# Ordering of the Pool engine's instructions around the block-diagonal B operand

A Trainium2 kernel in raw Bass, reviewed for correctness before it was run.

## The reference

~~~python
import math
import jax, jax.numpy as jnp
from jax import lax
import numpy as np
D_MODEL = 1024
BATCH = 1
SEQ = 128
DEPTH = 1
DEC_BATCH = 1
DEC_SEQ = 512
PAST_LEN = 128
GRID_W = 64
D_SSM = D_MODEL // 2
SSM_CH = 16
N_SSM_GROUPS = D_SSM // SSM_CH
SSM_STATE = 64
D_CONV = D_MODEL // 2
CONV_HEADS = 8
CONV_WIDTH = 3
D_MIX = D_SSM + D_CONV
D_IN = D_SSM + 3 * D_CONV
N_MOD = 6
PEER_HEADS = 8
PEER_NKEYS = 128
PEER_TOPK = 16
PEER_DQ = D_MODEL // 4
N_EXPERTS = PEER_NKEYS ** 2
TOKEN_BLOCK = 128
EPS = 1e-6
kernel_name = "hybrid_s5_shortconv_peer_diffusion_step"
def rmsnorm(x, g):
    xf = x.astype(jnp.float32)
    y = xf * lax.rsqrt(jnp.mean(xf * xf, axis=-1, keepdims=True) + EPS)
    return (y * g.astype(jnp.float32)).astype(x.dtype)
def _combine(left, right):
    a1, b1 = left
    a2, b2 = right
    return a1 * a2, a2 * b1 + b2
def s5_scan(u, h0, lam_re, lam_im, log_dt, b_re, b_im, c_re, c_im, reverse):
    f32 = jnp.float32
    lam = lax.complex(lam_re.astype(f32), lam_im.astype(f32))
    dt = jnp.exp(log_dt.astype(f32))[:, None]
    a_bar = jnp.exp(lam * dt)
    b_mat = lax.complex(b_re.astype(f32), b_im.astype(f32))
    b_bar = ((a_bar - 1.0) / lam)[..., None] * b_mat
    c_mat = lax.complex(c_re.astype(f32), c_im.astype(f32))
    bu = jnp.einsum("gnp,blgp->blgn", b_bar, u.astype(f32).astype(jnp.complex64))
    a = jnp.broadcast_to(a_bar, bu.shape)
    a_cum, h = lax.associative_scan(_combine, (a, bu), reverse=reverse, axis=1)
    h = h + a_cum * h0[:, None]
    y = jnp.einsum("gpn,blgn->blgp", c_mat, h).real
    h_last = h[:, 0] if reverse else h[:, -1]
    return y, h_last
def ssm_mixer(u, h0_f, h0_b, p):
    bn, seq_len, _ = u.shape
    ug = u.reshape(bn, seq_len, N_SSM_GROUPS, SSM_CH)
    y_f, h_f = s5_scan(ug, h0_f, p["lam_re"][0], p["lam_im"][0], p["log_dt"][0], p["b_re"][0], p["b_im"][0],
                       p["c_re"][0], p["c_im"][0], reverse=False)
    y_b, h_b = s5_scan(ug, h0_b, p["lam_re"][1], p["lam_im"][1], p["log_dt"][1], p["b_re"][1], p["b_im"][1],
                       p["c_re"][1], p["c_im"][1], reverse=True)
    y = (y_f + y_b).reshape(bn, seq_len, D_SSM) + p["d_skip"].astype(jnp.float32) * u.astype(jnp.float32)
    g = jax.nn.gelu(y)
    out = g * jax.nn.sigmoid(g @ p["w_glu"].astype(jnp.float32) + p["b_glu"].astype(jnp.float32))
    return out.astype(u.dtype), h_f, h_b
def short_conv(v, w, b, rows):
    bn, seq_len, ch = v.shape
    width = seq_len // rows
    vg = v.reshape(bn, rows, width, ch)
    vp = jnp.pad(vg, ((0, 0), (0, 0), (CONV_WIDTH // 2, CONV_WIDTH // 2), (0, 0)))
    y = sum(w[k] * vp[:, :, k:k + width] for k in range(CONV_WIDTH)) + b
    return y.reshape(bn, seq_len, ch)
def token_mixer(h, h0_f, h0_b, rows, p):
    bn, seq_len, _ = h.shape
    z = h @ p["w_in"]
    u, cb, cc, ch = jnp.split(z, [D_SSM, D_SSM + D_CONV, D_SSM + 2 * D_CONV], axis=-1)
    y_ssm, h_f, h_b = ssm_mixer(u, h0_f, h0_b, p)
    y_conv = cb * short_conv(cc * ch, p["conv_w"], p["conv_b"], rows)
    g = p["out_norm_g"]
    y_ssm = rmsnorm(y_ssm, g[:D_SSM])
    hd = D_CONV // CONV_HEADS
    y_conv = rmsnorm(y_conv.reshape(bn, seq_len, CONV_HEADS, hd), g[D_SSM:].reshape(CONV_HEADS, hd))
    y = jnp.concatenate([y_ssm, y_conv.reshape(bn, seq_len, D_CONV)], axis=-1)
    return y @ p["w_out"], h_f, h_b
def peer(h, w_query, sub_keys, expert_u, expert_v):
    bn, seq_len, d = h.shape
    xs = h.reshape(-1, TOKEN_BLOCK, d)
    sk = sub_keys.astype(jnp.float32)
    def block(xb):
        q = (xb @ w_query).astype(jnp.float32).reshape(TOKEN_BLOCK, PEER_HEADS, 2, PEER_DQ // 2)
        s = jnp.einsum("thse,sne->thsn", q, sk)
        s1, i1 = lax.top_k(s[:, :, 0], PEER_TOPK)
        s2, i2 = lax.top_k(s[:, :, 1], PEER_TOPK)
        cand = (s1[..., :, None] + s2[..., None, :]).reshape(TOKEN_BLOCK, PEER_HEADS, PEER_TOPK * PEER_TOPK)
        cidx = (i1[..., :, None] * PEER_NKEYS + i2[..., None, :]).reshape(TOKEN_BLOCK, PEER_HEADS, PEER_TOPK * PEER_TOPK)
        top, pos = lax.top_k(cand, PEER_TOPK)
        idx = jnp.take_along_axis(cidx, pos, axis=-1)
        gate = jax.nn.softmax(top, axis=-1)
        hid = jnp.einsum("thkd,td->thk", expert_u[idx], xb).astype(jnp.float32)
        act = (jax.nn.gelu(hid) * gate).astype(xb.dtype)
        return jnp.einsum("thk,thkd->td", act, expert_v[idx])
    return lax.map(block, xs).reshape(bn, seq_len, d)
def modulation(cond, w_mod, b_mod):
    m = jax.nn.silu(cond.astype(jnp.float32)) @ w_mod.astype(jnp.float32) + b_mod.astype(jnp.float32)
    return jnp.split(m, N_MOD, axis=-1)
def layer(x, cond, h0_f, h0_b, rows, p):
    sh1, sc1, g1, sh2, sc2, g2 = [m.astype(x.dtype) for m in modulation(cond, p["w_mod"], p["b_mod"])]
    h = rmsnorm(x, p["norm1_g"]) * (1 + sc1) + sh1
    y, h_f, h_b = token_mixer(h, h0_f, h0_b, rows, p)
    x = x + g1 * y
    h = rmsnorm(x, p["norm2_g"]) * (1 + sc2) + sh2
    x = x + g2 * peer(h, p["w_query"], p["sub_keys"], p["expert_u"], p["expert_v"])
    return x, h_f, h_b
def setup_inputs(seed: int = 0) -> dict:
    key = jax.random.key(seed)
    ks = jax.random.split(key, 32)
    f32 = jnp.float32
    def nrm(k, shape, scale):
        return scale * jax.random.normal(k, shape, f32)
    g_shape = (DEPTH, 2, N_SSM_GROUPS, SSM_STATE)
    n_idx = jnp.arange(SSM_STATE, dtype=f32)
    return {
        "x_prompt": nrm(ks[0], (BATCH, SEQ, D_MODEL), 1.0),
        "x_sample": nrm(ks[1], (DEC_BATCH, DEC_SEQ, D_MODEL), 1.0),
        "state_ssm_re": nrm(ks[2], (DEC_BATCH, DEPTH, 2, N_SSM_GROUPS, SSM_STATE), 0.1),
        "state_ssm_im": nrm(ks[3], (DEC_BATCH, DEPTH, 2, N_SSM_GROUPS, SSM_STATE), 0.1),
        "c": nrm(ks[4], (DEC_BATCH, D_MODEL), 1.0),
        "c_ctx": nrm(ks[5], (D_MODEL,), 1.0),
        "w_mod": nrm(ks[6], (DEPTH, D_MODEL, N_MOD * D_MODEL), 0.5 * D_MODEL ** -0.5),
        "b_mod": nrm(ks[7], (DEPTH, N_MOD * D_MODEL), 0.02),
        "norm1_g": 1.0 + nrm(ks[8], (DEPTH, D_MODEL), 0.05),
        "norm2_g": 1.0 + nrm(ks[9], (DEPTH, D_MODEL), 0.05),
        "w_in": nrm(ks[10], (DEPTH, D_MODEL, D_IN), D_MODEL ** -0.5),
        "lam_re": -0.5 + nrm(ks[11], g_shape, 0.01),
        "lam_im": math.pi * n_idx + nrm(ks[12], g_shape, 0.01),
        "log_dt": jax.random.uniform(ks[13], (DEPTH, 2, N_SSM_GROUPS), f32, math.log(1e-3), math.log(1e-1)),
        "b_re": nrm(ks[14], (DEPTH, 2, N_SSM_GROUPS, SSM_STATE, SSM_CH), (2 * SSM_CH) ** -0.5),
        "b_im": nrm(ks[15], (DEPTH, 2, N_SSM_GROUPS, SSM_STATE, SSM_CH), (2 * SSM_CH) ** -0.5),
        "c_re": nrm(ks[16], (DEPTH, 2, N_SSM_GROUPS, SSM_CH, SSM_STATE), (2 * SSM_STATE) ** -0.5),
        "c_im": nrm(ks[17], (DEPTH, 2, N_SSM_GROUPS, SSM_CH, SSM_STATE), (2 * SSM_STATE) ** -0.5),
        "d_skip": nrm(ks[18], (DEPTH, D_SSM), 1.0),
        "w_glu": nrm(ks[19], (DEPTH, D_SSM, D_SSM), D_SSM ** -0.5),
        "b_glu": nrm(ks[20], (DEPTH, D_SSM), 0.02),
        "conv_w": nrm(ks[21], (DEPTH, CONV_WIDTH, D_CONV), 0.5),
        "conv_b": nrm(ks[22], (DEPTH, D_CONV), 0.02),
        "out_norm_g": 1.0 + nrm(ks[23], (DEPTH, D_MIX), 0.05),
        "w_out": nrm(ks[24], (DEPTH, D_MIX, D_MODEL), D_MIX ** -0.5),
        "w_query": nrm(ks[25], (DEPTH, D_MODEL, PEER_HEADS * PEER_DQ), D_MODEL ** -0.5),
        "sub_keys": nrm(ks[26], (DEPTH, 2, PEER_NKEYS, PEER_DQ // 2), (PEER_DQ // 2) ** -0.5),
        "expert_u": nrm(ks[27], (DEPTH, N_EXPERTS, D_MODEL), D_MODEL ** -0.5),
        "expert_v": nrm(ks[28], (DEPTH, N_EXPERTS, D_MODEL), 0.5),
        "final_norm_g": 1.0 + nrm(ks[29], (D_MODEL,), 0.05),
    }
def reference(x_prompt, x_sample, state_ssm_re, state_ssm_im, c, c_ctx, w_mod, b_mod, norm1_g, norm2_g, w_in,
              lam_re, lam_im, log_dt, b_re, b_im, c_re, c_im, d_skip, w_glu, b_glu, conv_w, conv_b,
              out_norm_g, w_out, w_query, sub_keys, expert_u, expert_v, final_norm_g):
    f32 = jnp.float32
    rows = x_sample.shape[1] // GRID_W
    xp, xs = x_prompt, x_sample
    zero_state = jnp.zeros((x_prompt.shape[0], N_SSM_GROUPS, SSM_STATE), jnp.complex64)
    ctx_states = []
    for l in range(DEPTH):
        p = {
            "w_mod": w_mod[l], "b_mod": b_mod[l], "norm1_g": norm1_g[l], "norm2_g": norm2_g[l],
            "w_in": w_in[l], "lam_re": lam_re[l], "lam_im": lam_im[l], "log_dt": log_dt[l],
            "b_re": b_re[l], "b_im": b_im[l], "c_re": c_re[l], "c_im": c_im[l], "d_skip": d_skip[l],
            "w_glu": w_glu[l], "b_glu": b_glu[l], "conv_w": conv_w[l], "conv_b": conv_b[l],
            "out_norm_g": out_norm_g[l], "w_out": w_out[l], "w_query": w_query[l], "sub_keys": sub_keys[l],
            "expert_u": expert_u[l], "expert_v": expert_v[l],
        }
        xp, h_f, h_b = layer(xp, c_ctx[None, None, :], zero_state, zero_state, 1, p)
        ctx_states.append(jnp.stack([h_f, h_b], axis=1))
        h0_f = lax.complex(state_ssm_re[:, l, 0].astype(f32), state_ssm_im[:, l, 0].astype(f32))
        h0_b = lax.complex(state_ssm_re[:, l, 1].astype(f32), state_ssm_im[:, l, 1].astype(f32))
        xs, _, _ = layer(xs, c[:, None, :], h0_f, h0_b, rows, p)
    new_state = jnp.stack(ctx_states, axis=1)
    y_prompt = rmsnorm(xp, final_norm_g)
    y_sample = rmsnorm(xs, final_norm_g)
    return (y_prompt, y_sample, new_state.real, new_state.imag)
_drawn_inputs = setup_inputs
def setup_inputs(seed=0):
    import zlib
    import numpy as np
    out = dict(_drawn_inputs(seed))
    spreads = {}
    factors = {'state_ssm_re': 4.747,
     'state_ssm_im': 4.78,
     'norm2_g': 2.813,
     'lam_re': 4.541,
     'c_re': 2.743,
     'c_im': 2.801,
     'b_glu': 8.0,
     'conv_b': 7.373,
     'out_norm_g': 3.147}
    for name, (base, spread) in spreads.items():
        noise = np.random.default_rng([zlib.crc32(name.encode()), seed]).standard_normal(out[name].shape)
        drawn = base * np.exp(spread * noise) if base else spread * noise
        out[name] = __import__('jax').numpy.asarray(drawn.astype(out[name].dtype))
    for name, factor in factors.items():
        out[name] = (out[name] * factor).astype(out[name].dtype)
    return out
~~~

## The kernel before

This version failed with a data race:

~~~text
RaceCondition: Serialization hazard (Pool instruction with Q7 core 0 writing SBUF partitions 64-79 then Pool instruction with Q7 core 4 writing SBUF partitions 64-79): the earlier instruction is Pool instruction #40 and engine Pool is only synchronized with Pool instructions through #38 when the current instruction issues; two Q7 cores both reading, or both writing, the same 16 SBUF partitions at the same time can corrupt data and hang the Pool engine (seen on trn2 hardware). Make the Pool engine wait for the earlier instruction's completion before it issues the current one.
Earlier instruction:
I-12413 :  PL TensorCopy out=[dt.float32@r2_set+1129488:[[17408, 64], [32, 64], [1, 16]]] in=[dt.float32@mix_r_set+331776:[[5120, 64], [1, 1024]]]  update:S[bd_ready]++1
Current instruction:
I-12415 :  PL Memset wait:S[s_mm]>=16 out=[dt.float32@r1_set+6656:[[17408, 128], [1, 512]]] mode=Const constant=0  update:S[hbc_ready]++1
~~~

Parts that the change does not touch are left out, as marked.

~~~python
from contextlib import ExitStack
import concourse.bass as bass
from concourse import mybir
F32 = mybir.dt.float32
U32 = mybir.dt.uint32
I32 = mybir.dt.int32
ALU = mybir.AluOpType
ACT = mybir.ActivationFunctionType
AX = mybir.AxisListType
P = 128
D = 1024
KD = D // P
CTX = 128
LAT = 512
T = CTX + LAT
NBLK = T // P
ROW_W = 64
DS = D // 2
DC = D // 2
KS = DS // P
GC = 16
NG = DS // GC
NPAIR = NG // 2
NS = 64
Q = 8
NCC = CTX // Q
NCL = LAT // Q
NCH = NCC + NCL
NQ = 2 * NPAIR
NLAG = 2 * Q - 1
SEG = 16
NMOD = 6
NMT = NMOD * KD
MCH = 2
HEADS = 8
TOPK = 16
NKEY = 128
DQ = 256
SLOTS = 8
TG = 32
NTG = P // TG
EPS = 1e-6
NEG = -3.0e38
TWO_PI = 6.283185307179586
PI_IN = 3.1415925
# ... lines 46 to 48 left out
COL_BMOD = 0
COL_N1 = COL_BMOD + NMT
COL_N2 = COL_N1 + KD
COL_NF = COL_N2 + KD
COL_BGLU = COL_NF + KD
COL_CW = COL_BGLU + KS
COL_CB = COL_CW + 3 * KS
COL_OG = COL_CB + KS
NCOL = COL_OG + KD
# ... lines 58 to 67 left out
def build(nc, xT, condT, cols, w_mod, w_u, w_tiles, w_o, ssm, bc, dskip, skT, w_query, table, y_out, st_out, kfull):
    ctx = ExitStack()
    with ctx:
        def sb(name, shape, dt=F32):
            return ctx.enter_context(nc.sbuf_tensor(name, shape, dt))
        def sem(name):
            return ctx.enter_context(nc.semaphore(name))
        bank = [ctx.enter_context(nc.psum_tensor(f"bank{i}", [P, 512], F32)) for i in range(8)]
# ... lines 76 to 85 left out
        BP = [part(r, 0, 4096).rearrange("p (w q s c) -> p w q s c", w=4, q=8, s=Q) for r in (x_r, mix_r)]
        Bb = part(mix_r, 4096, 1024).rearrange("p (r q c) -> p r q c", r=2, q=NQ)
        dsk = part(x_r, 4096, 512)
        BPT = part(r1, 0, 8192).rearrange("p (q r n) -> p q r n", q=NQ, r=2)
        CP = part(r1, 8192, 9216).rearrange("p (r q j c) -> p r q j c", r=2, q=NQ, j=Q + 1)
# ... lines 91 to 99 left out
        U = part(r2, 4096, NG * NCH).rearrange("p (g c) -> p g c", g=NG)
        Bd = part(r2, 15360, 2048).rearrange("p (r q c) -> p r q c", r=2, q=NQ)
        HH = part(r2, 8192, NCH * 64).rearrange("p (c r d q) -> p c r d q", c=NCH, r=2, d=2)
        HHs = part(r2, 8192, NCH * 64).rearrange("p (c r x) -> p c r x", c=NCH, r=2)
        PR = part(r2, 6656, 512).rearrange("p (i x) -> p i x", i=SEG)
        PI = part(r2, 7168, 512).rearrange("p (i x) -> p i x", i=SEG)
        PT = part(r2, 7680, 512).rearrange("p (a i x) -> p a i x", a=2, i=SEG // 2)
        seg_a = part(r2, 15360, 1024).rearrange("p (i r x) -> p i r x", i=SEG, r=2)
        seg_b = part(r2, 16384, 1024).rearrange("p (i r x) -> p i r x", i=SEG, r=2)
        M = part(r1, 0, 4096).rearrange("p (g x) -> p g x", g=NG)
# ... lines 110 to 113 left out
        mixl = part(mix_r, 1024, 4096).rearrange("p (k t) -> p k t", k=KD)
        Ksb = part(mix_r, 1024, 4 * NLAG * GC).rearrange("p (q x) -> p q x", q=4)
        Yl = part(mix_r, 1024, 2048).rearrange("p (t x) -> p t x", t=Q)
        gTc = part(mix_r, 3072, 512).rearrange("p (k t) -> p k t", k=KS)
# ... lines 118 to 158 left out
        esel = wgt[:, :, :, :]
        diag16 = sb("diag16", [P, GC])
        dcol = sb("dcol", [P, 4])
        iota = sb("iota", [P, TOPK])
# ... lines 163 to 167 left out
        gs = sb("gs", [P, KD, 2])
        dm = sb("dm", [P, 4, GC])
        ssmv = sb("ssmv", [P, 5, NQ])
        sv = sb("sv", [P, 12, NQ])
        kint = sb("kint", [P, NQ], I32)
        AR = sb("AR", [P, 2, NQ])
        AI = sb("AI", [P, 2, NQ])
# ... lines 175 to 213 left out
        bb_ready = sem("bb_ready")
        bd_ready = sem("bd_ready")
        esel_ready = sem("esel_ready")
        ssm_act = sem("ssm_act")
# ... lines 218 to 313 left out
        NPR = TOPK // 2
        NALL = NBLK * HEADS
        NQC = 2 * HEADS
        NCONV = 3 * KS
        ACC = [(0, 1), (6, 7)]
        HID = [((4, 5), (0, 1)), ((4, 5), (6, 7))]
        YBANK = [(6, 7), (0, 5)]
        MBANK = [(0, 1, 4, 5), (2, 3, 4, 5)]
        HID_AT = {3: (0,), 4: (1,), 5: (2,), 6: (3,), 7: ()}
        CP_POOL = 8
        CW = MCH * P
        OUT_BANK = [4, 5, 7]
# ... lines 326 to 417 left out
        def _(pe):
# ... lines 419 to 526 left out
            mod_slab(17)
            pe.wait_ge(bd_ready, 1)
            pe.wait_ge(cp_ready, 2)
            pe.wait_ge(dm_ready, 1)
            for d in range(2):
                for gq in range(4):
                    for r in range(2):
                        for j in range(4):
                            q = d * NPAIR + gq * 4 + j
                            last = mm(bank[2 + d][TG * j:TG * j + TG, gq * P:(gq + 1) * P], Bd[:, r, q, :],
                                      CP[:, r, q, d:d + Q, :].rearrange("p j c -> p (j c)"), start=(r == 0), stop=(r == 1))
                last.then_inc(k_mm, 1)
# ... lines 539 to 542 left out
            for a in range(2):
                for s in range(Q):
                    lag0 = (Q - 1 - s) * GC
                    for j in range(4):
                        if a and s == 0 and j >= 2:
# ... lines 548 to 846 left out
        def _(act):
            A = nc.scalar.activation
# ... lines 849 to 1108 left out
        def _(dve):
            V = nc.vector
# ... lines 1111 to 1158 left out
            link(tt(sv[:, 4, :], sv[:, 4, :], sv[:, 2, :], ALU.mult), tt(sv[:, 6, :], sv[:, 6, :], sv[:, 2, :], ALU.mult))
            cf = [sv[:, v, :].rearrange("p (q a) -> p q a", a=1).broadcast_to([P, NQ, GC]) for v in (4, 6)]
            tb = tv[:, 0:NQ * GC].rearrange("p (q c) -> p q c", q=NQ)
            dve.wait_ge(ld_bc, 16)
            cmul([Bb[:, 0, :, :], Bb[:, 1, :, :]], cf, [bcs[:, 0, :, :], bcs[:, 1, :, :]], tb)
            V.tensor_copy(sv[:, 9, :], sv[:, 4, :]).then_inc(bb_ready, 1)
            dve.wait_ge(rms_act, 2)
# ... lines 1166 to 1168 left out
            def chunk_inputs(n):
# ... lines 1170 to 1173 left out
                q = slice(d * NPAIR + 8 * h, d * NPAIR + 8 * h + 8)
                pr, pi = (w[:, :, r, q].rearrange("p s (q a) -> p q s a", a=1).broadcast_to([P, 8, Q, GC]) for r in range(2))
                ni = (P9n[:, ::-1, :] if d == 0 else P9n)[:, :, q].rearrange("p s (q a) -> p q s a", a=1).broadcast_to([P, 8, Q, GC])
                br, bi = (Bb[:, r, q, :].rearrange("p q (a c) -> p q a c", a=1).broadcast_to([P, 8, Q, GC]) for r in range(2))
                o = [BP[n % 2][:, w4, :, :, :] for w4 in range(4)]
                tt(o[0], pr, br, ALU.mult)
# ... lines 1180 to 1201 left out
            for q4 in range(CP_POOL, NQ, 4):
                q = slice(q4, q4 + 4)
                J = Q + 1
                pw = [P9r[:, :, r, q].rearrange("p s (q a) -> p q s a", a=1).broadcast_to([P, 4, J, GC]) for r in range(2)]
                cv = [bcs[:, 2 + r, q, :].rearrange("p q (a c) -> p q a c", a=1).broadcast_to([P, 4, J, GC]) for r in range(2)]
                o = [CP[:, r, q, :, :] for r in range(2)]
                link(tt(o[0], pw[0], cv[0], ALU.mult), tt(ct, pw[1], cv[1], ALU.mult))
# ... lines 1209 to 1225 left out
            def lag_blocks():
                zero = (Q - 1) * GC
                dst = Ksb[:, :, zero:zero + GC]
                k3 = bank[3][:, :].rearrange("p (q x) -> p q x", q=4)
                dve.wait_ge(k_mm, 2)
# ... lines 1231 to 1234 left out
            NJ = NCH // SEG
# ... lines 1236 to 1302 left out
                last.then_inc(x1c_ready, 1)
            dve.wait_ge(rms_c, 3)
            link(V.reciprocal(rnx, rnx))
            dve.wait_ge(x1c_ready, 2)
            tt(hT[:, :, 0:CTX], xtc, rnx.rearrange("p (a t) -> p a t", a=1).broadcast_to([P, KD, CTX]), ALU.mult).then_inc(xsc_ready, 1)
            NT = 25
            def best_keys(cl, t):
                if t < NQC:
                    dve.wait_ge(sc_ev, t + 1)
                    dve.nop(nofuse=True)
                b, h8 = t // HEADS, t % HEADS
                src = sc if t < NQC else scst[:, h8, b - 2, :].rearrange("p (h n) -> p h n", h=2)
                cl(*[V.max(m16[:, h, 0:8], src[:, h, :]) for h in range(2)], hold=True)
                cl(*[V.max_index(i16[:, h, 0:8], m16[:, h, 0:8], src[:, h, :]) for h in range(2)],
                   *[V.match_replace(sc2[:, h, :], m16[:, h, 0:8], src[:, h, :], NEG) for h in range(2)], hold=True)
            def next_keys(cl, t):
                cl(*[V.max(m16[:, h, 8:16], sc2[:, h, :]) for h in range(2)], hold=True)
                cl(*[V.max_index(i16[:, h, 8:16], m16[:, h, 8:16], sc2[:, h, :]) for h in range(2)])
            def best_sums(cl, t):
                c2 = cand.rearrange("p (a b) -> p a b", a=TOPK)
                cl(tt(c2, m16[:, 0, :].rearrange("p (a b) -> p a b", b=1).broadcast_to([P, TOPK, TOPK]),
                      m16[:, 1, :].rearrange("p (a b) -> p a b", a=1).broadcast_to([P, TOPK, TOPK]), ALU.add), hold=True)
                cl(V.max(top[:, 0:8], cand), hold=True)
                cl(V.max_index(pos[:, 0:8], top[:, 0:8], cand), V.match_replace(cand2, top[:, 0:8], cand, NEG), hold=True)
            def next_sums(cl, t):
                cl(V.max(top[:, 8:16], cand2), ts(small[:, 0:1], top[:, 0:1], -1.0, None, ALU.mult), hold=True)
                V.max_index(pos[:, 8:16], top[:, 8:16], cand2).then_inc(cand_ready, 1)
                dve.wait_ge(cand_ready, t + 1)
            def match_places(cl, t):
                cl(ts(ab[:, :, 0], pos[:, :], 4, None, ALU.logical_shift_right), ts(ab[:, :, 1], pos[:, :], 15, None, ALU.bitwise_and),
                   ts(i12[:, 0, :], i16[:, 0, :], float(NKEY), None, ALU.mult), V.tensor_copy(i12[:, 1, :], i16[:, 1, :]))
                cl(tt(e4, ab[:, :, :].rearrange("p k (h j) -> p k h j", j=1).broadcast_to([P, TOPK, 2, TOPK]),
                      iota[:, :].rearrange("p (k h j) -> p k h j", k=1, h=1).broadcast_to([P, TOPK, 2, TOPK]), ALU.is_equal))
            def experts_and_gates(cl, t, par):
                cl(tt(e4, e4, i12.rearrange("p (k h) j -> p k h j", k=1).broadcast_to([P, TOPK, 2, TOPK]), ALU.mult))
                if t:
                    dve.wait_ge(gi_mm, t)
                cl(V.tensor_reduce(gi[:, 1, :], eq.rearrange("p (k x) -> p k x", k=TOPK), AX.X, ALU.add))
                dve.wait_ge(exp_done, t + 1)
                cl(V.reciprocal(small[:, 3:4], small[:, 1:2]))
                ts(gi[:, 0, :], e16, small[:, 3:4], None, ALU.mult).then_inc(gi_ready, 1)
            def take_experts(cl, t, par):
                dve.wait_ge(gi_mm, t + 1)
                out = bank[3][:, 0:2 * TOPK].rearrange("p (g a k) -> p a k g", g=NTG, a=2)
                cl(V.tensor_copy(gate[:, par, :].rearrange("p (k g) -> p k g", g=NTG), out[:, 0]))
                V.tensor_copy(gidx[:, par, :].rearrange("p (k g) -> p k g", g=NTG), out[:, 1]).then_inc(topk_done, 1)
            def topk_stage(cl, t, par, n):
                (best_keys, next_keys, best_sums, next_sums, match_places)[n](cl, t)
            e4 = eq.rearrange("p (k h j) -> p k h j", k=TOPK, h=2)
            def dot(G, par, k):
                s, tg = k % SLOTS, k % NTG
                if G % HEADS == 0 and k < NTG:
                    dve.wait_ge(h2c_ready, G // HEADS * NTG + tg + 1)
                dve.wait_ge(row_in[s], G * 32 + (k // SLOTS + 1) * 16)
                V.tensor_tensor_reduce(rows[:, s, 0:D], rows[:, s, 0:D], h2r[tg], 1.0, 0.0, ALU.mult, ALU.add,
                                       hid[:, par, k:k + 1]).then_inc(dot_done, 1)
            def weigh(G, par, g):
                n = NPR * G + g
                wl = Chain(dve, act_done, n)
                dve.wait_ge(gelu_done, n + 1)
                a = gel[:, par, 2 * g:2 * g + 2]
                wl(tt(a, a, gate[:, par, 2 * g:2 * g + 2], ALU.mult))
                if n >= 2:
                    dve.wait_ge(v_done, 2 * (n - 1) + SLOTS)
                tt(wgt[:, g % 2, :, :], fold[:, :].rearrange("p (a m) -> p a m", a=1).broadcast_to([P, 2, TG]),
                   a.rearrange("p (g m) -> p g m", m=1).broadcast_to([P, 2, TG]), ALU.mult).then_inc(wgt_ready, 1)
            pk = peer.rearrange("p (k t) -> p k t", k=KD)
            nf = colv[:, COL_NF:COL_NF + KD].rearrange("p (k a) -> p k a", a=1).broadcast_to([P, KD, P])
            def final_add(b):
                fl = Chain(dve, fin_seq, b * 4)
                xb = residual(b)
                dve.wait_ge(pt_mm, b + 1)
                g2 = modT[:, 5 * KD:6 * KD, min(b, 1):min(b, 1) + 1]
                for h in range(2):
                    sums = bank[4 + h][:, :].rearrange("p (k a t) -> p k a t", k=4, a=2)
                    last = [tt(pk[:, 4 * h:4 * h + 4, 64 * a:64 * a + 64], sums[:, :, a ^ h, :],
                               g2[:, 4 * h:4 * h + 4, :].broadcast_to([P, 4, 64]), ALU.mult) for a in range(2)]
                    fl(last[1])
                tt(xb, xb, pk, ALU.add).then_inc(x2_ready, 1)
            def final_norm(b):
                fl = Chain(dve, fin_seq, b * 4 + 2)
                xb = residual(b)
                dve.wait_ge(frt, b + 1)
                fl(V.reciprocal(frs[:, :], frs[:, :]))
                fl(tt(pk, xb, frs[:, :].rearrange("p (a t) -> p a t", a=1).broadcast_to([P, KD, P]), ALU.mult))
                tt(pk, pk, nf, ALU.mult).then_inc(out_ready, 1)
            ll = Chain(dve, lat_seq)
            def latent_front(n):
                if 3 <= n < 7:
                    m = n - 3
                    dve.wait_ge(sgl_ev, m + 1)
                    tt(mixl[:, m, :], mixl[:, m, :], gTl[:, m, :], ALU.mult).then_inc(glul_ev, 1)
                if n == 10:
                    dve.wait_ge(rms_l, 1)
                    ll(V.reciprocal(rsl, rsl))
                if n == 11:
                    dve.wait_ge(glul_ev, KS)
                    for m in range(KS):
                        last = stt(mixl[:, m, :], mixl[:, m, :], col(COL_OG + m), rsl, ALU.mult, ALU.mult)
                    last.then_inc(mixl_ready, 1)
                for i in range(KS):
                    c = 4 + 6 * i
                    if n == c + 5:
                        dve.wait_ge(ccl_ev, i + 1)
                        dve.wait_ge(zl_mm, KS + 3 * i + 2)
                        tt(ccl, ccl, bank[5][:, :], ALU.mult).then_inc(chl_ev, 1)
                        dve.wait_ge(chl_ev, i + 1)
                        ll(ts(cvl, ccl, col(COL_CW + KS + i), col(COL_CB + i), ALU.mult, ALU.add))
                    if n == c + 6:
                        pv, cv = (v.rearrange("p (r w) -> p r w", w=ROW_W) for v in (ccl, cvl))
                        ll(stt(cv[:, :, 1:ROW_W], pv[:, :, 0:ROW_W - 1], col(COL_CW + i), cv[:, :, 1:ROW_W], ALU.mult, ALU.add))
                        ll(stt(cv[:, :, 0:ROW_W - 1], pv[:, :, 1:ROW_W], col(COL_CW + 2 * KS + i), cv[:, :, 0:ROW_W - 1], ALU.mult, ALU.add))
                    if n == c + 7:
                        dve.wait_ge(zl_mm, KS + 3 * i + 3)
                        tt(mixl[:, KS + i, :], cvl, bank[7][:, :], ALU.mult).then_inc(cbl_ev, 1)
                    if n == c + 11:
                        dve.wait_ge(rms_l, 2 + i)
                        ll(V.reciprocal(rsl, rsl))
                        dve.wait_ge(cbl_ev, i + 1)
                        stt(mixl[:, KS + i, :], mixl[:, KS + i, :], col(COL_OG + KS + i), rsl, ALU.mult, ALU.mult).then_inc(mixl_ready, 1)
                for m in {36: (0, 1), 37: (2,), 38: (3,), 40: (4,), 42: (5,), 44: (6,), 46: (7,)}.get(n, ()):
                    if m == 0:
                        dve.wait_ge(ld_xl, 16)
                    dve.wait_ge(zol_mm, m + 1)
                    stt(xtl[:, m, :], bank[OUT_BANK[m % 3]][:, :], modT[:, 2 * KD + m, 1:2], xtl[:, m, :], ALU.mult, ALU.add).then_inc(x1l_ready, 1)
                if n == 49:
                    dve.wait_ge(rms_l, 6)
                    ll(V.reciprocal(rsl, rsl))
                    dve.wait_ge(x1l_ready, KD)
                if 49 <= n < 52:
                    k = slice(3 * (n - 49), min(3 * (n - 49) + 3, KD))
                    tt(hT[:, k, CTX:T], xtl[:, k, :], rsl.rearrange("p (a t) -> p a t", a=1).broadcast_to([P, k.stop - k.start, LAT]),
                       ALU.mult).then_inc(xsl_ready, 1)
            cl = Chain(dve, topk_seq)
            for n in range(5):
                topk_stage(cl, 0, 0, n)
            experts_and_gates(cl, 0, 0)
            take_experts(cl, 0, 0)
            assert cl.n == NT, cl.n
            for G in range(NALL):
                b, head = G // HEADS, G % HEADS
                e, t = G % 2, G + 1
                cl = Chain(dve, topk_seq, t * NT)
                for k in range(TOPK):
                    if t < NALL:
                        if k < 5:
                            topk_stage(cl, t, 1 - e, k)
                        if k == 5:
                            experts_and_gates(cl, t, 1 - e)
                        if k == 8:
                            take_experts(cl, t, 1 - e)
                    dot(G, e, k)
                    if k % 2 == 0 and G + k:
                        weigh(*((G, e, k // 2 - 1) if k else (G - 1, 1 - e, NPR - 1)))
                    if k % 2 == 0 and b == 0:
                        latent_front(NPR * G + k // 2)
                    if head == 0 and b and k == 11:
                        final_add(b - 1)
                    if head == 1 and b and k == 13:
                        final_norm(b - 1)
            weigh(NALL - 1, 1, NPR - 1)
            final_add(NBLK - 1)
            final_norm(NBLK - 1)
        @block.gpsimd
        def _(pool):
            G_ = nc.gpsimd
            link = Chain(pool, pool_seq)
            link(G_.memset(ident[:, :], 0.0), G_.memset(ones[:, :], 1.0),
                 G_.memset(headones[:, :], 0.0), G_.memset(eps_c[:, :], EPS), G_.memset(cond[:, :, :], 0.0))
            link(G_.affine_select(out=ident[:, :], in_=ident[:, :], compare_op=ALU.not_equal, fill=1.0, base=0,
                                  pattern=[[-1, P]], channel_multiplier=1))
            link(G_.memset(headones[0:64, 0:64], 1.0), G_.memset(headones[64:128, 64:128], 1.0))
            link(G_.tensor_tensor(fold[:, :], ident[:, 0:TG], ident[:, TG:2 * TG], ALU.add))
            for j in range(2, NTG):
                link(G_.tensor_tensor(fold[:, :], fold[:, :], ident[:, j * TG:(j + 1) * TG], ALU.add))
            G_.iota(iota[:, :], [[1, TOPK]], base=0, channel_multiplier=0, allow_small_or_imprecise_dtypes=True).then_inc(consts, 1)
            link(G_.memset(esel, 0.0), G_.tensor_tensor(diag16[:, :], fold[:, 0:GC], fold[:, GC:TG], ALU.add))
            for a in range(2):
                for b in range(2):
                    last = G_.tensor_copy(esel[:, a, b, b * GC:(b + 1) * GC], fold[:, a * GC:(a + 1) * GC])
            last.then_inc(esel_ready, 1)
            pool.wait_ge(p9_ready, 1)
            pool.wait_ge(ld_bc, 16)
            for q4 in range(0, CP_POOL, 4):
                q = slice(q4, q4 + 4)
                w = P9 if q4 < NPAIR else P9r
                J = Q + 1
                pw = [w[:, :, r, q].rearrange("p s (q a) -> p q s a", a=1).broadcast_to([P, 4, J, GC]) for r in range(2)]
                cv = [bcs[:, 2 + r, q, :].rearrange("p q (a c) -> p q a c", a=1).broadcast_to([P, 4, J, GC]) for r in range(2)]
                o = [CP[:, r, q, :, :] for r in range(2)]
                T_ = G_.tensor_tensor
                link(T_(o[0], pw[0], cv[0], ALU.mult), T_(tp, pw[1], cv[1], ALU.mult))
                link(T_(o[0], o[0], tp, ALU.subtract))
                link(T_(o[1], pw[0], cv[1], ALU.mult), T_(tp, pw[1], cv[0], ALU.mult))
                link(T_(o[1], o[1], tp, ALU.add))
                link(G_.tensor_scalar(o[1], o[1], -1.0, None, ALU.mult))
            pool.sem_inc(cp_ready, 1)
            pool.wait_ge(bb_ready, 1)
            pool.wait_ge(xs_ready, KD)
            link(G_.memset(Bd, 0.0))
            G_.tensor_copy(Bd[0:64, :, :, 0:GC], Bb[0:64, :, :, :])
            G_.tensor_copy(Bd[64:128, :, :, GC:2 * GC], Bb[64:128, :, :, :]).then_inc(bd_ready, 1)
            pool.wait_ge(s_mm, 16)
            G_.memset(Hbc[:, NCC:TG, :, :], 0.0).then_inc(hbc_ready, 1)
            pool.sem_inc(v_done, SLOTS)
            for G in range(NALL):
                e = G % 2
                pool.wait_ge(topk_done, G + 1)
                for k in range(TOPK):
                    pool.wait_ge(v_done, G * TOPK + (k + 1))
                    pool.nop(nofuse=True)
                    G_.indirect_dma_start(rows[:, k % SLOTS, :], None, table,
                                          bass.IndirectOffsetOnAxis(gidx[:, e, k:k + 1], 0)).then_inc(row_in[k % SLOTS], 16)
    return nc
def _layout(i):
    import numpy as np
    def colt(v):
        return np.asarray(v).reshape(-1, P).T
    a = {k: np.asarray(v) for k, v in i.items()}
    x = np.concatenate([a["x_prompt"][0], a["x_sample"][0]], axis=0)
    out = {"xT": x.reshape(T, KD, P).transpose(2, 1, 0)}
    out["condT"] = np.stack([a["c_ctx"], a["c"][0]]).reshape(2, KD, P).transpose(2, 1, 0)
    out["cols"] = np.concatenate(
        [colt(a["b_mod"][0]), colt(a["norm1_g"][0]), colt(a["norm2_g"][0]), colt(a["final_norm_g"]),
         colt(a["b_glu"][0]), colt(a["conv_w"][0]), colt(a["conv_b"][0]), colt(a["out_norm_g"][0])], axis=1)
    out["w_mod"] = a["w_mod"][0]
    w_in = a["w_in"][0]
    out["w_u"] = w_in[:, :DS].reshape(KD, P, DS).transpose(1, 0, 2)
    def tiles(w):
        return w.reshape(w.shape[0] // P, P, -1, P).transpose(2, 1, 0, 3)
    cb, cc, ch = (tiles(w_in[:, DS + j * DC:DS + (j + 1) * DC]) for j in range(3))
    conv = np.stack([cc, ch, cb], axis=1).reshape(3 * KS, P, KD, P)
    glu = tiles(a["w_glu"][0]).reshape(KS // 2, 2, P, KS, P).transpose(0, 2, 1, 3, 4)
    out["w_tiles"] = np.concatenate([conv, glu.reshape(KS // 2, P, KD, P)], axis=0)
    out["w_o"] = tiles(a["w_out"][0]).transpose(1, 0, 2, 3)
    def states(v):
        v = v.reshape((2, NPAIR, 2, NS) + v.shape[3:])
        v = np.moveaxis(v, (2, 3), (0, 1))
        return v.reshape((P, NQ) + v.shape[4:])
    dt = np.broadcast_to(a["log_dt"][0][:, :, None], (2, NG, NS))
    out["ssm"] = np.stack([states(v) for v in (a["lam_re"][0], a["lam_im"][0], dt, a["state_ssm_re"][0, 0], a["state_ssm_im"][0, 0])], axis=1)
    out["bc"] = np.stack([states(a["b_re"][0]), states(a["b_im"][0]),
                          states(a["c_re"][0].transpose(0, 1, 3, 2)), states(a["c_im"][0].transpose(0, 1, 3, 2))], axis=1)
    out["dskip"] = np.broadcast_to(a["d_skip"][0][None], (NCH, DS))
    out["skT"] = a["sub_keys"][0].transpose(2, 0, 1)
    out["w_query"] = a["w_query"][0].reshape(KD, P, -1).transpose(1, 0, 2)
    out["table"] = np.concatenate([a["expert_u"][0], a["expert_v"][0]], axis=1)
    return {k: np.ascontiguousarray(v) for k, v in out.items()}
def kernel(**inputs):
    import numpy as np
    import concourse.bacc as bacc
    from concourse.bass_utils import run_bass_kernel_spmd
    arrays = _layout(inputs)
    nc = bacc.Bacc("TRN2", target_bir_lowering=False, num_devices=1)
    args = [nc.dram_tensor(n, a.shape, mybir.dt.from_np(a.dtype), kind="ExternalInput").ap() for n, a in arrays.items()]
    args.append(nc.dram_tensor("y_out", (P, KD, T), F32, kind="ExternalOutput").ap())
    args.append(nc.dram_tensor("st_out", (P, 2, NQ), F32, kind="ExternalOutput").ap())
    args.append(nc.dram_tensor("kfull", (DS, NLAG * GC), F32, kind="Internal").ap())
    build(nc, *args)
    r = run_bass_kernel_spmd(nc, [arrays], core_ids=[0]).results[0]
    y = np.ascontiguousarray(r["y_out"].transpose(2, 1, 0)).reshape(T, D)
    st = r["st_out"].reshape(2, NS, 2, 2, NPAIR).transpose(2, 3, 4, 0, 1).reshape(2, 1, 1, 2, NG, NS)
    return (np.ascontiguousarray(y[:CTX]).reshape(1, CTX, D), np.ascontiguousarray(y[CTX:]).reshape(1, LAT, D),
            np.ascontiguousarray(st[0]), np.ascontiguousarray(st[1]))
~~~

## The change

The Pool engine builds `Bd`, the block-diagonal form of `Bb`, with one clear and two half-partition copies, and later clears the padding columns of `Hbc`. The change puts both copies on the Pool chain, so the engine waits for each copy before it issues anything else. It then raises `bd_ready` from the sequencer, in the same way that `cp_ready` is already raised. This separates the 64-partition copies from the 128-partition memset that follows.

~~~diff
--- before.py
+++ after.py
@@ -1499,10 +1499,11 @@
             pool.sem_inc(cp_ready, 1)
             pool.wait_ge(bb_ready, 1)
             pool.wait_ge(xs_ready, KD)
             link(G_.memset(Bd, 0.0))
-            G_.tensor_copy(Bd[0:64, :, :, 0:GC], Bb[0:64, :, :, :])
-            G_.tensor_copy(Bd[64:128, :, :, GC:2 * GC], Bb[64:128, :, :, :]).then_inc(bd_ready, 1)
+            link(G_.tensor_copy(Bd[0:64, :, :, 0:GC], Bb[0:64, :, :, :]))
+            link(G_.tensor_copy(Bd[64:128, :, :, GC:2 * GC], Bb[64:128, :, :, :]))
+            pool.sem_inc(bd_ready, 1)
             pool.wait_ge(s_mm, 16)
             G_.memset(Hbc[:, NCC:TG, :, :], 0.0).then_inc(hbc_ready, 1)
             pool.sem_inc(v_done, SLOTS)
             for G in range(NALL):
~~~

## The check

The check is the build for the chip, then a run in the instruction-level simulator with its race detector on. The run must end, and the outputs must be finite and agree with the reference within bounds. The ways it can end:

A. it passes
B. a data race: two accesses to the same memory (SBUF, PSUM or DRAM) that nothing orders, a PSUM bank conflict among them
C. a semaphore race: a wait that different increments can meet, or an increment or clear that is not ordered with a wait and can change what the wait sees
D. deadlock or hang: instructions wait on each other for ever, whether the build finds the cycle, the simulator stops, or the run times out
E. NaN or inf turns up in an output or on the way
F. wrong values: finite, but they differ from the reference by more than the check allows
G. a read of memory that was never written or still holds another tile's data, or an access out of bounds
H. the build refuses the kernel: no space, an operand or instruction that the hardware rules do not allow, or a check of the builder such as low-precision accumulation
I. the chip stops the program with an error

## The review, before the run

**The reported hazard.** The second copy starts at partition 64, and the message shows Q7 core 0 serving partitions 64-79. The `Hbc` memset covers 128 partitions, so core 4 serves 64-79. The Trainium skill's GPSIMD page says that consecutive Pool instructions are not a barrier between cores and that a completion wait is needed where one reads partitions that a different core wrote in the preceding one. The only wait before the memset was on `s_mm`, which did not carry Pool instruction #40.

**Does the edit supply that wait?** `NT = 25` equals the number of DVE instructions passed through `cl` per top-k round (2+4+2+2+1+1+2+2+4+1+1+1+1+1). So `Chain` counts one increment per instruction and waits for the running total. The two new `link(...)` calls add two increments and two waits on `pool_seq`, both met by the copy just issued. Pool is then synchronised through #40 before the memset. There is no cycle, because Pool waits only for itself.

**`bd_ready`.** It is still raised exactly once, now by `pool.sem_inc(bd_ready, 1)` after both copies are known complete. PE's `pe.wait_ge(bd_ready, 1)` therefore covers both halves of `Bd`. A bare sequencer increment would not prove completion, but the preceding chain wait does. `pool.sem_inc(cp_ready, 1)` follows the same pattern. Each copy now carries one update, so nothing is doubled.

**Other Pool pairs.**
- The clear of `Bd` is linked before the first copy.
- The half-partition `headones` memsets are linked before the next 128-partition operation.
- After the `Hbc` memset Pool issues only gathers, each behind `topk_done`, much later in the data flow. Safe provided a consumer of `hbc_ready` precedes top-k.

**`Bd` contents.** Partitions 0-63 fill columns 0-15, partitions 64-127 fill columns 16-31, and the rest is zeroed first. No value changes with this edit.

**K matmuls in PSUM.** For each `gq`, `r` 0 starts and `r` 1 finishes a given quadrant `j` before the next `gq` starts there. No open group loses its written bits.

**Gather ring.** `v_done` starts at 8 and Pool waits for `G*16+k+1`, so row n waits until row n-8 is consumed. `row_in` reaches 32 per slot per `G`, matching `G * 32 + (k // SLOTS + 1) * 16`. `gidx` is rewritten at `k == 8`, after dots 0-7 have proved that the preceding gathers using that parity landed.

**Least trusted place.** `Bd` occupies `r2` 15360-17407, exactly the range of `seg_a` and `seg_b`. The old message says that `s_mm >= 16` did not bring Pool past #38. Under transitive tracking, the sixteenth `s_mm` increment therefore does not follow PE's `bd_ready` wait. A scan released by `s_mm` alone could overwrite `Bd` while the K matmuls still read it.

The visible guard is `dve.wait_ge(k_mm, 2)` in `lag_blocks`, defined just before the scan code. Its call site is not shown. If it runs before the first write to `seg_a`, the alias is closed, because `k_mm` rises once per direction after the last read. The earlier failure may have stopped the run before this point was tested.

`Bb` at `mix_r` 4096-5119 is overlapped by `mixl[:, 6:8]`, which is written far later in `latent_front`. `Hbc` words 6656-7167 of `r1` lie inside `BPT`; `s_mm >= 16` is meant to cover its last read.

**Numerics and build.** No arithmetic, dtype, shape or allocation changes. The added instructions are ordinary waits and one increment.

The named hazard is closed with the right count. The residual risk is in code after the old stopping point, mainly another race.

A 0.67, B 0.17, C 0.03, D 0.03, E 0.01, F 0.05, G 0.02, H 0.01, I 0.01

Forecast: A

## The result

The version gave wrong values.

~~~text
output 0 (1, 128, 1024): relative error 4.616e-02 (under 2e-2 is asked for); farthest at (0, 54, 287): 1.0161644220352173 for 0.5026608109474182
output 1 (1, 512, 1024): relative error 1.243e-01 (under 2e-2 is asked for); farthest at (0, 31, 417): -1.9223542213439941 for 0.5668138265609741
output 2 (1, 1, 2, 32, 64): relative error 6.186e-05 (under 2e-2 is asked for); farthest at (0, 0, 0, 19, 54): 0.023876573890447617 for 0.023906420916318893
output 3 (1, 1, 2, 32, 64): relative error 6.775e-05 (under 2e-2 is asked for); farthest at (0, 0, 0, 22, 53): 0.011430401355028152 for 0.011458273977041245
~~~

## The repair

A later version passed the same check. Against the failing version:

~~~diff
--- before.py
+++ after.py
@@ -1196,19 +1196,20 @@
             chunk_inputs(0)
             mod_take(0)
             gains(1, COL_N1, 2)
             for n in range(1, 4):
                 chunk_inputs(n)
             ct = tv.rearrange("p (q j c) -> p q j c", q=4, j=Q + 1)
             for q4 in range(CP_POOL, NQ, 4):
                 q = slice(q4, q4 + 4)
                 J = Q + 1
-                pw = [P9r[:, :, r, q].rearrange("p s (q a) -> p q s a", a=1).broadcast_to([P, 4, J, GC]) for r in range(2)]
+                w = P9 if q4 < NPAIR else P9r
+                pw = [w[:, :, r, q].rearrange("p s (q a) -> p q s a", a=1).broadcast_to([P, 4, J, GC]) for r in range(2)]
                 cv = [bcs[:, 2 + r, q, :].rearrange("p q (a c) -> p q a c", a=1).broadcast_to([P, 4, J, GC]) for r in range(2)]
                 o = [CP[:, r, q, :, :] for r in range(2)]
                 link(tt(o[0], pw[0], cv[0], ALU.mult), tt(ct, pw[1], cv[1], ALU.mult))
                 link(tt(o[0], o[0], ct, ALU.subtract))
                 link(tt(o[1], pw[0], cv[1], ALU.mult), tt(ct, pw[1], cv[0], ALU.mult))
                 link(stt(o[1], o[1], -1.0, ct, ALU.mult, ALU.subtract))
                 if q4 == CP_POOL + 12:
                     mod_take(1)
             V.tensor_copy(sv[:, 10, :], sv[:, 4, :]).then_inc(cp_ready, 1)
~~~

## Why

**The fault.** The table `CP` holds, for each of the `NQ` = 32 direction-and-pair columns, C times powers of the discretised state matrix. Columns 0–15 are the forward direction and 16–31 the backward one: the K matmuls use `q = d * NPAIR + gq * 4 + j`, with `NPAIR` = 16.

Two engines fill the table. Pool runs `range(0, CP_POOL, 4)` with `CP_POOL = 8`, so it does columns 0–7 and picks the table by direction: `w = P9 if q4 < NPAIR else P9r`. The Vector engine runs `range(CP_POOL, NQ, 4)`, that is `q4` = 8, 12, 16, 20, 24, 28. It always reads `P9r`:

`pw = [P9r[:, :, r, q].rearrange(...)`

At `q4` = 8 and 12 the columns still belong to the forward direction. Columns 8–15 therefore get the backward table. By `_layout`, which reshapes to `(2, NPAIR, 2, NS)`, these are the forward states of SSM groups 16–31.

**The arithmetic.** The definitions of `P9` and `P9r` are left out, so their order is inferred from use. The K matmuls read `CP[:, r, q, d:d + Q, :]`: slots 0–7 forward and 1–8 backward. That fits powers 0..8 in forward slot order and 8..0 in backward slot order, because both slices then hold powers 0–7. With `P9r` in a forward column, slot s holds power 8−s instead of s. Slots 0–7 hold powers 8..1, and only slot 4 is right. The forward lag blocks for `d` = 0, `gq` = 2 and 3 in `bank[2]` are then wrong. Any other reader of these `CP` columns gets wrong powers too, except in slot 4.

The values stay finite, which matches the report: output 0 is off by 4.616e-02 and output 1 by 1.243e-01, where 2e-2 is asked for. Outputs 2 and 3, the new SSM states of the prompt, agree to better than 7e-5. In the reference the states depend on the input matrix and the state powers, not on C. So the report gives no sign of an error in what the states are made from, and C, from which `CP` is built, is not part of that.

**The repair.** It adds `w = P9 if q4 < NPAIR else P9r` to the Vector loop and reads `w` in `pw`. Trips 8 and 12 then use `P9`; trips 16 to 28 keep `P9r`. These are its only changed lines, and the later version passed the same check. This is a cure: the operands of the products change, and no wait, order or bound does.

**What has nothing to do with it.** The Vector loop stands unchanged in the version that failed with the Pool race, so the fault was already there. The reviewed edit, the two `link(...)` calls and `pool.sem_inc(bd_ready, 1)`, did its work: the serialization hazard is not reported again, and the run reached the comparison of outputs. The sign handling of the two loops also agrees. Pool forms the sum and multiplies by −1.0, and the Vector engine computes `stt(o[1], o[1], -1.0, ct, ALU.mult, ALU.subtract)`, which is the same value.

**Not settled.** The share of the error that comes through the lag kernels, through other uses of `CP`, and through changed expert choices in the PEER stage is not shown. Nor is the reason why output 1 is farther off than output 0.

## On a chip

Yes, a chip would also give wrong outputs: the Vector engine would be handed the wrong power table for columns 8–15, and no timing or checker rule is involved. This rests on the code and on the repaired run in the simulator; no run on a chip is shown.

## The review in hindsight

The step that went wrong is the use made of "No arithmetic, dtype, shape or allocation changes." The sentence is true of the edit, but it was used as if the earlier version's values were known to be right. That version had stopped at a race, and no comparison with the reference was shown for it. Wrong values got 0.05, and the doubt about code after the old stopping point went to another race instead.

The printed code was enough to find the fault. The review never set the two `CP` loops side by side. Pool has `w = P9 if q4 < NPAIR else P9r`, yet with `CP_POOL = 8` its `q4` is only 0 or 4, so its `P9r` branch is never taken. The Vector loop starts at 8, below `NPAIR` = 16, and has no such choice. It is right only if `CP_POOL` is at least 16.

The reading of the Pool hazard and of the `bd_ready` count was right. The suspected overlap of `Bd` with `seg_a` brought no race: the run ended without one, and the repair leaves it alone.

## What to carry to other kernels

When a version stopped on a race, its numbers are untested, so a correct fix to the race says nothing about the values; review the arithmetic as if it were new. Where two engines share the filling of one table, put the two loops side by side and run the split constant through both: every case distinction in one loop needs its counterpart in the other for the indices that loop really visits. A branch that its own loop range can never reach is a sign that the other loop may need it. Outputs that agree suggest looking first at the operands they do not use.
